# A change to a kernel

A Trainium2 kernel in Tile. Each change is traced through the code before it is run; then its result is given, and at the end why.

## The inputs

From the reference program:

~~~python
D_MODEL = 1024
BATCH = 1
SEQ = 1024
DEPTH = 1
DEC_BATCH = 8
DEC_SEQ = 8
PAST_LEN = 8192
PAGE_SIZE = 128
SGU_WIDTH = D_MODEL
SGU_GROUPS = 4
SGU_CHUNK = 128
MLSTM_WIDTH = D_MODEL
MLSTM_HEADS = 4
MLSTM_DK = MLSTM_WIDTH // MLSTM_HEADS
MLSTM_DV = MLSTM_WIDTH // MLSTM_HEADS
MLSTM_CHUNK = 128
POOL_WIDTH = D_MODEL
POOL_WINDOWS = (2, 4, 8, 16)
POOL_GROUPS = 4
POOL_BUF = 15
N_BRANCH = 3
EPS = 1e-6
IN_SIZES = (N_BRANCH * D_MODEL, SGU_WIDTH, SGU_WIDTH, SGU_WIDTH,
            MLSTM_WIDTH, MLSTM_WIDTH, MLSTM_WIDTH, MLSTM_WIDTH, MLSTM_WIDTH,
            MLSTM_HEADS, MLSTM_HEADS, POOL_WIDTH, POOL_WIDTH)
N_IN = sum(IN_SIZES)
kernel_name = "gated_sgu_mlstm_pool_decoder_step"
_first_inputs = setup_inputs
_narrow_inputs = setup_inputs
~~~

The reference program's inputs, by name, type and shape:

~~~text
x_prompt: float32 [1, 1024, 1024]
x_sample: float32 [8, 8, 1024]
c_prompt: float32 [1, 1024]
c_sample: float32 [8, 1024]
state_mlstm_C: float32 [1, 8, 4, 256, 256]
state_mlstm_n: float32 [1, 8, 4, 256]
state_mlstm_m: float32 [1, 8, 4]
state_pool: float32 [1, 8, 15, 1024]
w_mod: float32 [1, 1024, 3072]
b_mod: float32 [1, 3072]
norm_g: float32 [1, 1024]
w_in: float32 [1, 1024, 13320]
b_if: float32 [1, 8]
sgu_ln_g: float32 [1, 1024]
sgu_ln_b: float32 [1, 1024]
w_sgu: float32 [1, 4, 128, 128]
b_sgu: float32 [1, 4, 128]
mlstm_norm_g: float32 [1, 1024]
w_pool: float32 [1, 4, 256, 256]
pool_scale: float32 [1, 1024]
w_br_a: float32 [1, 1024, 1024]
w_br_b: float32 [1, 1024, 1024]
w_br_c: float32 [1, 1024, 1024]
w_out: float32 [1, 1024, 1024]
final_norm_g: float32 [1024]
~~~

## The kernel

This version passes the check below. Parts that the changes do not touch are left out, as marked.

~~~python
import numpy as np
import concourse.bacc as bacc
import concourse.bass as bass
import concourse.tile as tile
from concourse import mybir
from concourse.bass_utils import run_bass_kernel_spmd
F32 = mybir.dt.float32
F32R = mybir.dt.float32r
AF = mybir.ActivationFunctionType
ALU = mybir.AluOpType
PSUM = bass.MemoryType.PSUM
DRAM = bass.MemoryType.DRAM
D = 1024
TP = 1024
NB = 8
TS = 64
T = TP + TS
NH = 4
KT = 8
EPS = 1e-6
# ... lines 21 to 27 left out
PW = 264
HT = 272
MG7 = 5
PACE = 1.5
class Stream:
# ... lines 33 to 41 left out
        self.live = 0
# ... lines 43 to 46 left out
    def add(self, src, cols=256, seven=False):
# ... lines 48 to 55 left out
    def raw(self, name):
        self.live += 1
        return self.kb.wraw.tile([128, 528], F32, tag="raw", name=self.kb.nm(name))
    def load(self):
        if self.nload >= len(self.loads):
            return
        p, q = self.loads[self.nload]
        t = p["raw"][q] = self.raw("raw")
        if p["seven"]:
            kh, f = ((0, 0), (0, 1), (1, 1), (1, 0))[q]
            self.kb.nc.sync.dma_start(t[:, :512], p["src"][kh, f])
        else:
            c = p["cols"]
            self.kb.nc.sync.dma_start(t[:, : 2 * c].rearrange("p (k c) -> p k c", c=c), p["src"][:, q * 2 : q * 2 + 2, :])
        self.nload += 1
    def fetch(self, want):
        while self.nload < min(want, len(self.loads)):
            if self.live >= self.RAW - 1 and self.nload >= self.steps[self.nprep][2]:
                p, j, _ = self.steps[self.nprep]
# ... lines 75 to 77 left out
    def flush(self):
        if self.pending is not None:
            lo, src, hi = self.pending
            self.pending = None
            self.kb.V.tensor_tensor(out=lo, in0=src, in1=hi.bitcast(F32), op=ALU.subtract)
    def step(self):
# ... lines 84 to 89 left out
        raw = p["raw"]
        n = 512 if p["seven"] else 2 * p["cols"]
        V = kb.V
# ... lines 93 to 110 left out
        hi, lo = (kb.wsp.tile([128, 528], F32R, tag="u", name=kb.nm(x))[:, :n] for x in ("whi", "wlo"))
# ... lines 112 to 124 left out
        if self.pending is not None and any(self.pending[0] is u[1] for u in p["u"][:n]):
# ... lines 126 to 132 left out
class Builder:
# ... lines 134 to 138 left out
        self.V = tc.nc.vector
        self.A = tc.nc.scalar
        self.G = tc.nc.gpsimd
        self.PE = tc.nc.tensor
        self.S = tc.nc.sync
# ... lines 144 to 149 left out
    def nm(self, s):
        self.uid += 1
        return f"{s}_{self.uid}"
    def slot(self, shape, dt=F32, name="s"):
        n = int(np.prod(shape[1:]))
        assert n <= SW, shape
        t = self.slots.tile([128, SW], dt, tag="s", name=self.nm(name))
        v = t[: shape[0], :n]
        if len(shape) == 3:
            v = v.rearrange("p (a b) -> p a b", b=shape[2])
        elif len(shape) == 4:
            v = v.rearrange("p (a b c) -> p a b c", b=shape[2], c=shape[3])
        return v
    def ps(self):
        return self.psum.tile([128, 512], F32, tag="ps", name=self.nm("ps"))
    def const(self, shape, name, dt=F32):
        return self.consts.tile(shape, dt, name=name)
    def cload(self, key, shape=None, src=None):
        src = self.i[key] if src is None else src
        t = self.const(list(shape or src.shape), "c_" + key)
        self.S.dma_start(t, src)
        return t
    def split(self, src, hi, lo):
        self.A.copy(hi, src)
        self.V.tensor_tensor(out=lo, in0=src, in1=hi.bitcast(F32), op=ALU.subtract)
# ... lines 175 to 181 left out
        self.V.scalar_tensor_tensor(out=t, in0=y, scalar=-0.5, in1=x, op0=ALU.mult, op1=ALU.mult)
        self.V.tensor_tensor(out=t, in0=t, in1=y, op=ALU.mult)
        self.V.scalar_tensor_tensor(out=y, in0=t, scalar=1.5, in1=y, op0=ALU.add, op1=ALU.mult)
# ... lines 185 to 202 left out
    def prep_some(self, panel, u, total):
        self.st.flush()
        want = -(-NQ * (u + 2) // max(1, total - 1))
        nxt = self.st.queue.index(panel) + 1
# ... lines 207 to 246 left out
    def a_panel(self, panel, acts, stack, evac, cols=256, order=range(9)):
# ... lines 248 to 250 left out
        for u, t in enumerate(order):
            p = self.ps()
            if t < 8:
                ts = slice(t * 128, t * 128 + 128)
                for k in range(KT):
                    ah, al = acts[k]
                    for j, (a, w) in enumerate(((ah, 0), (ah, 1), (al, 0))):
                        self.PE.matmul(p[:, :cols], a[:, ts], part(panel, w, k, cs),
                                       start=(k == 0 and j == 0), stop=(k == KT - 1 and j == 2))
# ... lines 260 to 262 left out
            else:
                for k in range(KT):
                    for j in range(2):
                        self.PE.matmul(p[:, :cols], stack[:, k, :], part(panel, j, k, cs),
                                       start=(k == 0 and j == 0), stop=(k == KT - 1 and j == 1))
                r = self.tmp.tile([64, PW], F32, tag="smp", name=self.nm("smp"), bufs=2)
                self.A.copy(r[:, :cols], p[64:128, :cols])
# ... lines 270 to 275 left out
    def seven(self, panel, B, evac, scale=None):
        V, A, PE, st = self.V, self.A, self.PE, self.st
        bank = {}
        for x, ns in (("p", (1, 2)), ("y", (5, 3)), ("x", (6,)), ("z", (7, 4))):
            t = self.pairs.tile([128, 2, 512], F32, tag=x, name=self.nm(x))
# ... lines 281 to 283 left out
        def temp(name):
            return self.tmp.tile([128, 2 * HT], F32, tag="tt", name=self.nm(name), bufs=5).rearrange("p (g n) -> p g n", g=2)
# ... lines 286 to 290 left out
        for i, n in enumerate(self.ORDER):
            st.need(panel, i + 1)
            wh, wl = panel["u"][i]
            for g in range(2):
                gs = slice(g * HT, g * HT + HT)
                for j in range(4):
                    bh, bl = B[n][j]
                    ks = slice(j * 128, j * 128 + 128)
                    for m, (w, b) in enumerate(((wh, bh), (wh, bl), (wl, bh))):
                        PE.matmul(bank[n][:, g, :HT], w[:, ks], b[:, gs], start=(n in (1, 5, 6, 7) and j == 0 and m == 0),
                                  stop=(j == 3 and m == 2), skip_group_check=True)
            st.units -= 1
            if n == 1:
                u = temp("u")
                if scale is None:
                    A.copy(u, cut(1))
# ... lines 307 to 324 left out
            for _ in range(2):
# ... lines 326 to 331 left out
    def build(self):
        tc = self.tc
        with (
            tc.tile_pool(name="consts", bufs=1) as self.consts,
            tc.tile_pool(name="wraw", bufs=Stream.RAW) as self.wraw,
            tc.tile_pool(name="wsp", bufs=2 * Stream.UNITS) as self.wsp,
            tc.tile_pool(name="tmp", bufs=3) as self.tmp,
            tc.tile_pool(name="slots", bufs=34) as self.slots,
            tc.tile_pool(name="dram", bufs=1, space=DRAM) as self.dram,
# ... lines 341 to 345 left out
    def body(self):
        i = self.i
        self.st = st = Stream(self)
# ... lines 349 to 368 left out
        self.vd = self.dtile([T, D], "vd")
        self.od = self.dtile([T, D], "od")
        self.zd = [self.dtile([128, T], f"zd{f}") for f in range(8)]
        self.uzd = self.dtile([8, 128, T], "uzd")
        self.vad = self.dtile([T, D], "vad")
# ... lines 374 to 380 left out
        self.gated = self.dtile([9, D], "gated")
        tc = self.tc
        with tc.tile_pool(name="psumA", bufs=8, space=PSUM) as self.psum:
            self.start()
        with tc.tile_pool(name="pairs", bufs=1, space=PSUM) as self.pairs:
            self.seven_panels()
        with tc.tile_pool(name="psumB", bufs=8, space=PSUM) as self.psum:
            self.inputs_of_mixers()
            self.merge_gates()
            self.finish()
    def start(self):
        i, V, A, G, PE, S = self.i, self.V, self.A, self.G, self.PE, self.S
        smp = slice(TP, T)
        bview = lambda ap: ap.rearrange("p (b j) -> p b j", j=8)
        bcol = lambda ap: ap.unsqueeze(2).to_broadcast([128, 8, 8])
        cnt = {}
# ... lines 397 to 403 stand in the diff
            n = nxt("ml")
            raws[n] = [self.slot([128, 4, 256], name="ss") for _ in range(2)]
            for j in range(2):
                S.dma_start(raws[n][j], i["w_mod"][panels[n]][:, 4 * j : 4 * j + 4, :])
        def x_load():
            k = nxt("xl")
            xs[k] = self.slot([128, T], name="x")
            S.dma_start(xs[k], i["xT"][k])
        cT = self.const([128, KT, 9], "cT")
        S.dma_start(cT, i["cT"])
        bmod = self.cload("bmodT")
        ng = self.cload("norm_gT")
        zero = self.zero = self.const([128, 64], "zero")
        G.memset(zero, 0.0)
        def keep_warm(n=4):
            p = self.ps()
            for _ in range(n):
                PE.matmul(p[:64, :64], zero, zero, start=True, stop=True)
        keep_warm(20)
        self.mhalf = self.const([128, 16], "mhalf")
# ... lines 424 to 450 stand in the diff
                if n < 4:
# ... lines 452 to 470 stand in the diff
            hi = self.slot([128, T], F32R, name="xhi")
            A.activation(hi[:, :TP], x[:, :TP], AF.Copy, scale=am[:, k, 0:1])
            V.tensor_tensor(out=bview(x[:, smp]), in0=bview(x[:, smp]), in1=bcol(am[:, k, 1:9]), op=ALU.mult)
            A.copy(hi[:, smp], x[:, smp])
            xsp[k] = [hi, None]
        def x_low():
            k = nxt("xlo")
            x = xs[k]
            hi = xsp[k][0]
            lo = xsp[k][1] = self.slot([128, T], F32R, name="xlo")
            V.scalar_tensor_tensor(out=lo[:, :TP], in0=x[:, :TP], scalar=am[:, k, 0:1], in1=hi[:, :TP].bitcast(F32),
                                   op0=ALU.mult, op1=ALU.subtract)
            V.tensor_tensor(out=lo[:, smp], in0=x[:, smp], in1=hi[:, smp].bitcast(F32), op=ALU.subtract)
        def mms(part):
            n = nxt(part)
            w, k = (w0, w1)[n // KT], n % KT
            if part == "high" and k == 0:
                sums.append([self.ps() for _ in range(6)])
            ah, al = xsp[k]
            for u in range(6):
                f, (g0, m) = u // 3, GROUPS[u % 3]
                fs = slice(f * 128, f * 128 + 128)
                for j, (ww, a) in enumerate(((1, al),) if part == "low" else ((1, ah), (0, ah))):
                    PE.matmul(sums[-1][u][:, :m], self.st.part(w, 1 - ww, k, fs), a[:, g0 : g0 + m],
                              start=(k == 0 and part == "high" and j == 0), stop=(k == KT - 1 and part == "low"))
# ... lines 496 to 507 stand in the diff
            b = nxt("rr")
            t0, t1 = ((0, 4), (4, 9))[b]
            ps = [self.ps() for _ in range(-(-(t1 - t0) // 4))]
            for t in range(t0, t1):
                m = 128 if t < 8 else 64
                o = (t - t0) % 4 * 128
                PE.matmul(ps[(t - t0) // 4][:, o : o + m], rs[:m, t : t + 1].to_broadcast([m, 128]), self.ident[:m, :m],
                          start=True, stop=True)
            for q, p in enumerate(ps):
                o = (t0 + 4 * q) * 128
                n = min(t1 * 128, o + 512, T) - o
                A.copy(rb[0][:, o : o + n], p[:, :n])
        def h_scale():
            k = nxt("hs")
            x = xs[k]
            V.scalar_tensor_tensor(out=x[:, :TP], in0=x[:, :TP], scalar=am[:, k, 0:1], in1=rb[0][:, :TP], op0=ALU.mult,
                                   op1=ALU.mult)
            V.tensor_tensor(out=x[:, smp], in0=x[:, smp], in1=rb[0][:, smp], op=ALU.mult)
            V.tensor_tensor(out=bview(x[:, smp]), in0=bview(x[:, smp]), in1=bcol(sm[:, k, 1:9]), op=ALU.add)
        def h_make():
            k = nxt("hm")
            x = xs[k]
# ... lines 530 to 532 left out
            self.split(x, hh, hl)
            self.h.append((hh, hl))
# ... lines 535 to 537 left out
        def shift_split():
            self.scs2 = self.slot([128, KT, 64], F32R, name="scs2")
            V.tensor_copy(self.scs2, zero.unsqueeze(1).to_broadcast([128, KT, 64]))
            A.copy(self.scs2[:, :, 0:9], sm)
            V.tensor_tensor(out=self.scs2[:, :, 32:41], in0=sm, in1=self.scs2[:, :, 0:9].bitcast(F32), op=ALU.subtract)
        def shift_mm():
            w = (w0, w1)[nxt("sh")]
            p = self.ps()
            for k in range(KT):
                for j in range(2):
                    PE.matmul(p[:64, :256], self.scs2[:, k, :], self.st.part(w, j, k, slice(0, 256)),
                              start=(k == 0 and j == 0), stop=(k == KT - 1 and j == 1))
            t = self.tmp.tile([64, PW], F32, tag="smp", name=self.nm("smp"), bufs=2)
            A.copy(t[:, :256], p[:64, :256])
            turned.append(t)
            self.st.units -= 4
        def shift_turn():
            t = turned.pop(0)
            p = self.ps()
            for j in range(2):
                PE.matmul(p[:, j * 16 : j * 16 + 9], t[:, j * 128 : j * 128 + 128], self.sel, start=True, stop=True)
            r = self.tmp.tile([128, 2, 9], F32, tag="sw", name=self.nm("sw"), bufs=2)
            V.tensor_copy(r, p[:, 0:32].rearrange("p (f x) -> p f x", x=16)[:, :, 0:9])
            sw.append(r)
        def raw_rows():
            r = [self.slot([128, T], name="row") for _ in range(2)]
            for u in range(6):
# ... lines 565 to 570 left out
                else:
                    A.copy(d, sums[-1][u][:, :n])
            rows.append(r)
        def finish_rows(n):
            shift_turn()
            yield
            for f in range(2):
                r = rows[n][f]
                if n == 0:
                    V.tensor_tensor(out=r, in0=r, in1=rb[0], op=ALU.mult)
                A.activation(r[:, :TP], r[:, :TP], AF.Identity, bias=sw[n][:, f, 0:1])
                V.tensor_tensor(out=bview(r[:, smp]), in0=bview(r[:, smp]), in1=bcol(sw[n][:, f, 1:9]), op=ALU.add)
                G.dma_start(self.qd[2 * n + f], r)
                yield
            rows[n] = None
            if n == 0:
# ... lines 587 to 601 stand in the diff
        self.B = {n: [None] * 4 for n in range(1, 8)}
        self.t2 = {}
        self.t4 = {}
        self.side = [finish_rows(0), finish_rows(1)] + [self.gen_factors(j) for j in range(4)]
        self.pace = 2
        self.b_panel(self.pan["q", 2], self.h, self.evac_rows(2, self.qd))
        while len(self.side) > 2:
            self.advance(self.side)
# ... lines 610 to 616 left out
        self.xs = None
        self.pace = 1
    def gen_factors(self, j):
        V, A = self.V, self.A
        W = 2 * HT
        a, b = self.xs.pop(j), self.xs.pop(j + 4)
        a0, a1, b0, b1 = a[:, :W], a[:, W:], b[:, :W], b[:, W:]
        V.tensor_tensor(out=a0, in0=a1, in1=a0, op=ALU.subtract)
        V.tensor_tensor(out=a1, in0=b1, in1=a1, op=ALU.subtract)
        yield
        V.tensor_tensor(out=b1, in0=b1, in1=a0, op=ALU.subtract)
        V.tensor_tensor(out=b0, in0=b0, in1=b1, op=ALU.subtract)
        yield
        t13 = [self.slot([128, T], F32R, name="t13") for _ in range(2)]
        self.split(a, *t13)
        yield
        if j % 2 == 0:
            self.t2[j // 2] = [self.slot([128, T], F32R, name="t2") for _ in range(2)]
        half = slice((j % 2) * W, (j % 2) * W + W)
        t2 = [t[:, half] for t in self.t2[j // 2]]
        self.split(b1, *t2)
        self.t4[j] = b0
        lo, up = slice(0, W), slice(W, T)
        both = lambda t, s: tuple(x[:, s] for x in t)
        self.B[1][j] = both(self.h[j], lo)
        self.B[2][j] = both(self.h[j + 4], lo)
        self.B[3][j] = both(self.h[j + 4], up)
        self.B[4][j] = both(self.h[j], up)
        self.B[5][j] = both(t13, lo)
# ... lines 646 to 648 left out
    def put_t4(self, j):
        self.split(self.t4.pop(j), *self.B[4][j])
    def seven_panels(self):
        V, A, G, S = self.V, self.A, self.G, self.S
        W = 2 * HT
        view = lambda t: t.rearrange("p (g n) -> p g n", g=2)
        for nm_, n in self.SEVEN:
            if nm_ != "za":
                rows = {}
            def row(f, t, rows=rows):
                if f not in rows:
                    rows[f] = [self.slot([128, T], name="row"), 0]
# ... lines 661 to 665 left out
            def evac(f, t, src, nm_=nm_):
                d = row(f, t)
                if nm_ == "k":
                    if (f, t) == (0, 0):
                        A.mul(d, src, 0.0625)
                    else:
                        A.copy(d, src)
# ... lines 673 to 678 left out
                else:
                    x = self.tmp.tile([128, W], F32, tag="tt", name=self.nm("ev"), bufs=5)
# ... lines 681 to 690 left out
        self.hs = self.slot([128, KT, 128], F32R, name="hstack")
        for k in (4, 5, 6, 7, 0, 1, 2, 3):
            hh, hl = self.h[k]
            A.copy(self.hs[:, k, 0:64], hh[:, TP:T].bitcast(F32))
            G.tensor_copy(self.hs[:, k, 64:128], hl[:, TP:T].bitcast(F32))
        self.B = None
    def evac_rows(self, n, dst):
        st = {}
        def evac(f, g, ps):
            g0, w = GROUPS[g]
            if f not in st:
                st[f] = [self.slot([128, T], name="row"), 0]
            self.A.copy(st[f][0][:, g0 : g0 + w], ps)
            st[f][1] += 1
            if st[f][1] == 3:
                self.G.dma_start(dst[2 * n + f], st.pop(f)[0])
        return evac
    def gen_gate(self):
        i, V, S, PE = self.i, self.V, self.S, self.PE
        row = self.slot([9, D], name="gate")
        ga = self.const([128, KT, 9], "ga")
        def load(n):
            if n == 4:
                return None
            w = [self.slot([128, 4, 256], name="wg") for _ in range(2)]
            for j in range(2):
                S.dma_start(w[j], i["w_mod"][8 + n][:, j * 4 : j * 4 + 4, :])
            return w
        nxt = load(0)
        yield
        for n in range(4):
            w, nxt = nxt, load(n + 1)
            p = self.ps()
            for j in range(2):
                for k in range(KT):
                    PE.matmul(p[:, j * 16 : j * 16 + 9], w[k // 4][:, k % 4, j * 128 : j * 128 + 128], self.sc[:, k, :],
                              start=(k == 0), stop=(k == KT - 1))
                yield
            for j in range(2):
                V.tensor_scalar(ga[:, 2 * n + j, :], p[:, j * 16 : j * 16 + 9], self.bmodg[:, 2 * n + j : 2 * n + j + 1], 0.5,
                                ALU.add, ALU.mult)
        yield
        for b in range(2):
            p = self.ps()
            for k in range(4):
                PE.transpose(p[:9, k * 128 : k * 128 + 128], ga[:, 4 * b + k, :], self.ident)
            V.tensor_copy(row[:, 512 * b : 512 * b + 512], p[:9, :512])
            yield
        self.G.dma_start(self.gated, row)
        yield
    def inputs_of_mixers(self):
        i, V, A, G, S = self.i, self.V, self.A, self.G, self.S
        self.w_sguT = self.slot([128, NH, 128], name="sgc")
        self.bsgu = self.slot([128, 8, 128], name="bsgu")
        S.dma_start(self.w_sguT, i["w_sguT"])
        self.w_sguS = self.cload("w_sguS")
        cm = self.slot([128, 128], name="keep")
        S.dma_start(cm, i["keep"])
        cms = self.slot([64, 64], name="keepS")
        S.dma_start(cms, i["keepS"])
        for j in range(2):
            S.dma_start(self.bsgu.rearrange("p (g j) t -> p g j t", j=2)[:, :, j, :], i["b_sgu"].partition_broadcast(128))
        self.maskp = self.cload("maskp")
        self.masks = self.cload("masks")
        self.bmodg = self.cload("bmodgT")
        self.bmask = self.cload("bmask")
        self.bif = self.cload("b_ifT")
        self.sm0 = self.cload("state_mT")
        self.n0 = self.cload("state_nT")
        self.ngc = self.cload("mnorm_gT")
        self.psc = self.cload("pool_scaleT")
        self.invc = self.const([128, NH, 16], "invc")
        S.dma_start(self.invc, i["invcnt"].partition_broadcast(128))
        for g in range(NH):
            V.tensor_tensor(out=self.w_sguT[:, g, :], in0=self.w_sguT[:, g, :], in1=cm, op=ALU.mult)
            V.tensor_tensor(out=self.w_sguS[:, g, :], in0=self.w_sguS[:, g, :], in1=cms, op=ALU.mult)
# ... lines 767 to 772 left out
        self.gsb = self.const([128, 9, 8], "gsb")
        for n in range(4):
            self.a_panel(self.pan["v", n], self.h, self.hs, self.evac_tok(n, self.vd, "copy"),
# ... lines 776 to 781 left out
    def evac_tok(self, n, dst, kind):
        V, A = self.V, self.A
        st = {}
        def evac(t, src):
# ... lines 786 to 790 left out
            if kind == "copy":
                if m == 64:
                    V.tensor_copy(out, v)
                else:
                    A.copy(out, v)
# ... lines 796 to 799 left out
            if src.shape[1] > 256:
                A.copy(self.gsb[:m, t, :], src[:, 256:264])
# ... lines 802 to 808 left out
    def gen_sgu(self):
        i, V, A, G, PE, S = self.i, self.V, self.A, self.G, self.PE, self.S
        lg = self.slot([128, D], name="lng")
        lb = self.slot([128, D], name="lnb")
        S.dma_start(lg, i["sgu_ln_g"].partition_broadcast(128))
        S.dma_start(lb, i["sgu_ln_b"].partition_broadcast(128))
        mv = self.const([128, 9, 2], "ln_mv")
        var = self.const([128, 9], "ln_var")
        rs = self.const([128, 9], "ln_rs")
        rt = self.const([128, 9], "ln_rt")
        def load(t):
            m = 128 if t < 8 else 64
            a = self.slot([128, D], name="va")
            S.dma_start(a[:m], self.vad[t * 128 : t * 128 + m])
            return a
        def stats(t, a):
            m = 128 if t < 8 else 64
            b6 = self.tmp.tile([128, 2, 6], F32, tag="b6", name=self.nm("b6"))
# ... lines 827 to 829 left out
            V.tensor_scalar(var[:m, t : t + 1], mv[:m, t, 1:2], EPS, None, ALU.add)
            self.rsqrt_start(rs[:m, t : t + 1], var[:m, t : t + 1])
        def norm(t, a):
            m = 128 if t < 8 else 64
            self.rsqrt_end(rs[:m, t : t + 1], var[:m, t : t + 1], rt[:m, t : t + 1])
            V.tensor_scalar(a[:m], a[:m], mv[:m, t, 0:1], rs[:m, t : t + 1], ALU.subtract, ALU.mult)
# ... lines 836 to 841 left out
        def mix(t, a, b):
            m = 128 if t < 8 else 64
            p = self.ps()
            for j in range(4):
                f = 4 * b + j
                w = self.w_sguT[:, f // 2, :] if t < 8 else self.w_sguS[:, f // 2, :]
                PE.matmul(p[:, j * 128 : j * 128 + m], a[:m, f * 128 : f * 128 + 128], w, start=True, stop=True)
            return p
        def bias(t, s, b, p):
# ... lines 851 to 854 left out
            else:
                for j in range(4):
                    f = 4 * b + j
                    V.scalar_tensor_tensor(
                        out=s[:, f, :m].rearrange("p (c t) -> p c t", t=8),
                        in0=p[:, j * 128 : j * 128 + m].rearrange("p (c t) -> p c t", t=8), scalar=0.5,
                        in1=self.bsgu[:, f, 0:8].unsqueeze(1).to_broadcast([128, 8, 8]), op0=ALU.mult, op1=ALU.add)
        a, nxt = load(0), load(1)
# ... lines 863 to 866 left out
        stats(1, nxt)
# ... lines 868 to 870 left out
        for t in range(9):
            m = 128 if t < 8 else 64
            ts = slice(t * 128, t * 128 + m)
            s = self.slot([128, 8, 128], name="s")
            uz = self.slot([128, 8, 128], name="uz")
            S.dma_start(uz[:, :, :m], self.uzd[:, :, ts].rearrange("f p t -> p f t"))
            p0 = mix(t, a, 0)
            if t < 8:
                norm(t + 1, nxt)
# ... lines 880 to 882 left out
            after = load(t + 2) if t < 7 else None
            if t < 8:
                shift(t + 1, nxt)
# ... lines 886 to 888 left out
            G.dma_start(self.yd[0][:, :, ts].rearrange("f p t -> p f t"), s[:, :, :m])
            if after is not None:
                stats(t + 2, after)
            a, nxt = nxt, after
# ... lines 893 to 895 left out
    def gen_gates(self):
        i, V, A, G, PE, S = self.i, self.V, self.A, self.G, self.PE, self.S
        row = lambda nm_: self.slot([NH, T], name=nm_)
        kp, ng = row("kp"), row("ngr")
        S.dma_start(kp, i["rst"])
        S.dma_start(ng, i["rstneg"])
        ir, fr = row("ir"), row("fr")
        for which, dst in ((0, ir), (1, fr)):
            for b in range(3):
                p = self.ps()
                n = 0
                for t in range(b * 4, min(9, b * 4 + 4)):
                    m = 128 if t < 8 else 64
                    PE.transpose(p[:NH, n : n + m], self.gsb[:m, t, which * 4 : which * 4 + 4], self.ident[:m, :m])
# ... lines 910 to 913 left out
        V.scalar_tensor_tensor(out=ab, in0=fr, scalar=-1.0, in1=fr, op0=ALU.mult, op1=ALU.max)
        A.activation(ab, ab, AF.Exp, scale=-1.0)
        yield
        A.activation(ab, ab, AF.Ln, bias=1.0)
        V.scalar_tensor_tensor(out=fr, in0=fr, scalar=0.0, in1=ab, op0=ALU.min, op1=ALU.subtract)
# ... lines 919 to 922 left out
        V.tensor_tensor(out=ir, in0=ir, in1=b, op=ALU.subtract)
# ... lines 924 to 927 left out
        mc = self.const([NH, 17], "mc")
# ... lines 929 to 951 left out
        V.tensor_tensor(out=dec, in0=mc[:, :16], in1=me, op=ALU.subtract)
        A.activation(dec, dec, AF.Exp)
        G.dma_start(self.decd, dec)
        V.tensor_tensor(out=mns, in0=me[:, 8:16], in1=b[:, TP + 7 : T : 8], op=ALU.add)
# ... lines 956 to 963 left out
        V.tensor_tensor(out=b, in0=b, in1=m, op=ALU.add)
        A.activation(b, b, AF.Exp, scale=-1.0)
# ... lines 966 to 992 left out
    def pool_branch(self):
        i, V, A, G, S = self.i, self.V, self.A, self.G, self.S
# ... lines 995 to 997 left out
        for g in range(4):
# ... lines 999 to 1022 left out
            def gen_pool(g=g, w=w, pbs=pbs, pss=pss, wsl=wsl):
                pooled = {}
                gates = {}
                for f in range(2):
                    pb, sb = pbs[f], pss[f]
                    cur, cs = pb, sb
                    bufs = [self.slot([128, 16 + TP], name="pa") for _ in range(2 if w > 2 else 1)]
# ... lines 1030 to 1053 left out
                    hi = self.slot([128, T], F32R, name="phi")
                    lo = self.slot([128, T], F32R, name="plo")
# ... lines 1056 to 1083 left out
    def merge_gates(self):
        V, A, G, S = self.V, self.A, self.G, self.S
# ... lines 1086 to 1107 left out
        self.raws = []
# ... lines 1109 to 1114 left out
    def prep_load(self, x):
# ... lines 1116 to 1118 left out
        lo = self.slot([128, T], F32R, name="ylo")
        raw = lo.bitcast(F32)
        self.S.dma_start(raw, self.ybd[k] if x == 1 else self.yd[x][k])
        if x == 1:
# ... lines 1123 to 1125 left out
            raw = z
        self.raws.append((raw, lo))
    def prep_split(self, x):
        if self.raws:
            raw, lo = self.raws.pop(0)
            hi = self.slot([128, T], F32R, name="yhi")
# ... lines 1132 to 1140 left out
    def lstm_tail(self, c, m, t1, st6, den, h0=0, nh=NH):
        V, G = self.V, self.G
# ... lines 1143 to 1147 left out
        V.tensor_tensor(out=r, in0=den[:m, :nh], in1=self.cols[:m, 1, c, h0 : h0 + nh], op=ALU.max)
        V.reciprocal(r, r)
        V.tensor_tensor(out=v, in0=r, in1=r, op=ALU.mult)
        V.tensor_tensor(out=v, in0=v, in1=mv[:m, :nh, 1], op=ALU.mult)
# ... lines 1152 to 1155 left out
        V.tensor_tensor(out=rs, in0=rs, in1=r, op=ALU.mult)
# ... lines 1157 to 1159 left out
    def lstm_out(self, m, t1, t0):
        V, G, PE = self.V, self.G, self.PE
# ... lines 1162 to 1177 left out
    def gen_prompt(self):
        V, A, G, PE, S = self.V, self.A, self.G, self.PE, self.S
        C = [self.slot([128, 2, 2, 258], name="C") for _ in range(2)]
        def loads(s):
            c, hp = divmod(s, 2)
            x = dict(s=s, c=c, hp=hp, t0=c * 128)
            ts = slice(c * 128, c * 128 + 128)
# ... lines 1185 to 1218 left out
            x["ps"] = self.ps()
# ... lines 1220 to 1232 left out
            V.tensor_tensor(out=E, in0=x["ps"][:, :256].rearrange("p (h t) -> p h t", t=128), in1=E, op=ALU.mult)
# ... lines 1234 to 1285 left out
        nxt = loads(0)
# ... lines 1287 to 1291 left out
        for s in range(17):
# ... lines 1293 to 1302 left out
            if x:
                weigh(x)
                nxt = loads(s + 1) if s < 15 else None
# ... lines 1306 to 1332 left out
    def gen_sample(self):
        i, V, A, G, PE, S = self.i, self.V, self.A, self.G, self.PE, self.S
# ... lines 1335 to 1344 left out
        V.tensor_tensor(out=rb[:m, 0], in0=rb[:m, 0], in1=self.masks.unsqueeze(1).to_broadcast([m, NH, m]), op=ALU.add)
# ... lines 1346 to 1356 left out
        V.tensor_tensor(out=E[:, 1], in0=p[:m, : NH * m].rearrange("p (h t) -> p h t", t=m), in1=E[:, 0], op=ALU.mult)
# ... lines 1358 to 1401 left out
        def load(n):
            if n >= 16:
                return
            h, b2 = divmod(n, 4)
            Ct = pair[n] = self.slot([128, 2, 2, 258], name="C0")
            for b in range(2):
                S.dma_start(Ct[:, b, :, 0:256], i["state_C"][2 * b2 + b, h].rearrange("(d p) e -> p d e", p=128))
            G.tensor_copy(Ct[:, :, :, 256], self.n0[:, h, 2 * b2 : 2 * b2 + 2, :])
            G.memset(Ct[:, :, :, 257:258], 0.0)
# ... lines 1411 to 1430 left out
            u = self.tmp.tile([64, PW], F32, tag="smp", name=self.nm("smp"), bufs=2)
# ... lines 1432 to 1442 left out
        for x in range(32):
# ... lines 1444 to 1462 left out
            if bb % 2:
                G.tensor_copy(no[:, h, bb - 1 : bb + 1, :], pair.pop(x // 2)[:, :, :, 256])
                load(x // 2 + 2)
            if bb == 7:
                kms.pop(h)
# ... lines 1468 to 1483 left out
    def finish(self):
        i, V, A, G, S = self.i, self.V, self.A, self.G, self.S
# ... lines 1486 to 1490 left out
        for xi, x in enumerate((2, 0, 1)):
            for n in range(4):
                mg = {}
                def load(f, x=x, xi=xi, n=n, mg=mg):
                    mg[f] = self.slot([128, T], name="mgr")
                    S.dma_start(mg[f], self.mgd[x * 8 + 2 * n + f])
                    if xi == 2:
                        merged[2 * n + f] = self.slot([128, T], F32R, name="merged")
                        S.dma_start(merged[2 * n + f].bitcast(F32), self.merd[2 * n + f])
                def evac(f, g, ps, x=x, xi=xi, n=n, mg=mg, load=load):
                    g0, w = GROUPS[g]
                    ft = 2 * n + f
                    if f not in mg:
                        load(f)
# ... lines 1505 to 1510 left out
                    elif xi == 2:
                        lo = merged[ft]
                        d = mg[f]
                        V.tensor_tensor(out=m, in0=lo[:, g0 : g0 + w].bitcast(F32), in1=m, op=ALU.add)
                        if g == 0:
                            mh[ft] = (self.slot([128, T], F32R, name="mhi"), lo)
                        if n == 3:
                            self.split(d[:, g0 : g0 + w], mh[ft][0][:, g0 : g0 + w], lo[:, g0 : g0 + w])
                        elif g == 2:
                            self.split(d, mh[ft][0], lo)
                acts = self.acts[x]
                if n == 2 and xi == 0:
                    self.side2.append(self.prep_y(0))
                if n == 3 and xi == 1:
                    self.drain()
                    self.side2.append(self.prep_y(1))
# ... lines 1527 to 1538 left out
        acts = [mh[k] for k in range(KT)]
        mstack = self.slot([128, KT, 128], F32R, name="mstack")
        for k in range(KT):
            A.copy(mstack[:, k, 0:64], acts[k][0][:, TP:].bitcast(F32))
            A.copy(mstack[:, k, 64:128], acts[k][1][:, TP:].bitcast(F32))
        gp = self.slot([128, D], name="gp")
        S.dma_start(gp, self.gated[0].partition_broadcast(128))
        gs = self.slot([64, D], name="gs")
        for b in range(8):
            S.dma_start(gs[b * 8 : b * 8 + 8], self.gated[1 + b].partition_broadcast(8))
        fg = self.slot([128, D], name="fg")
        S.dma_start(fg, i["final_norm_g"].partition_broadcast(128))
        xo = []
        for t in range(9):
            m = 128 if t < 8 else 64
            r = self.slot([128, D], name="xo")
            S.dma_start(r[:m], i["x_tok"][t * 128 : t * 128 + m])
            xo.append(r)
        ssq = self.const([128, 9, 4], "ssq")
        fin = self.const([128, 9, 4], "fin")
        def final(t, stage):
# ... lines 1560 to 1562 left out
            if stage == 0:
                V.tensor_reduce(s, ssq[:m, t, :], mybir.AxisListType.X, ALU.add)
                V.tensor_scalar(v, s, 1.0 / D, EPS, ALU.mult, ALU.add)
# ... lines 1566 to 1577 left out
        for n in range(4):
            cs = slice(n * 256, n * 256 + 256)
            def evac(t, src, n=n, cs=cs):
# ... lines 1581 to 1586 left out
                tt = self.tmp.tile([128, 2 * HT], F32, tag="tt", name=self.nm("tt"), bufs=5)
                V.tensor_tensor(out=tt[:m, :256], in0=gt[:m, cs], in1=src, op=ALU.mult)
                V.tensor_tensor(out=x, in0=x, in1=tt[:m, :256], op=ALU.add)
                t2 = self.tmp.tile([128, 2 * HT], F32, tag="tt", name=self.nm("tt"), bufs=5)
                A.activation(t2[:m, :256], x, AF.Square, accum_out=ssq[:m, t, n : n + 1])
# ... lines 1592 to 1598 left out
_BLOCKS = (("mg", 0, 12), ("u", 3072, 4), ("va", 4096, 4), ("za", 5120, 4), ("q", 6144, 4), ("k", 7168, 4),
           ("v", 8192, 4), ("ob", 9216, 4), ("zb", 10240, 4), ("p", 11272, 4), ("zc", 12296, 4))
_PANEL = {}
_n = 0
for _name, _c0, _cnt in _BLOCKS:
    _PANEL[_name] = _n
    _n += _cnt
Builder.PANEL = _PANEL
Builder.SEVEN = tuple((b, n) for b in ("k", "zb", "zc") for n in range(4)) + tuple(
# ... lines 1608 to 1617 stand in the diff
    f = np.float32
    L = {}
    tok = np.concatenate([a["x_prompt"][0], a["x_sample"].reshape(TS, D)], 0)
    L["x_tok"] = tok
    L["xT"] = tok.T.reshape(8, 128, T)
    c = np.concatenate([a["c_prompt"], a["c_sample"]], 0)
    L["cT"] = c.T.reshape(8, 128, 9).transpose(1, 0, 2)
    wm = a["w_mod"][0]
    sel = np.zeros((64, 9), f)
    sel[np.arange(9), np.arange(9)] = 1.0
    sel[32 + np.arange(9), np.arange(9)] = 1.0
    L["sel"] = sel
    def panels(w):
        n = w.shape[1] // 256
        return w.reshape(8, 128, n, 256).transpose(2, 1, 0, 3)
    L["w_mod"] = panels(wm)
    bm = a["b_mod"][0]
    L["bmodT"] = bm[:2048].reshape(2, 8, 128).transpose(2, 0, 1)
    L["bmodgT"] = bm[2048:].reshape(8, 128).T
    feat = lambda v: v.reshape(8, 128).T
    L["norm_gT"] = feat(a["norm_g"][0])
    wi = a["w_in"][0]
    L["w_in"] = panels(np.concatenate([wi[:, c0 : c0 + 256 * n] for _, c0, n in _BLOCKS], 1))
    c0 = {b: c for b, c, _ in _BLOCKS}
    w7 = np.concatenate([wi[:, c0[b] : c0[b] + 1024] for b in ("k", "zb", "zc", "u", "za")]
                        + [wi[:, : 256 * MG7]], 1)
    L["w_in7"] = w7.reshape(2, 4, 128, 20 + MG7, 2, 128).transpose(3, 0, 4, 2, 1, 5).reshape(20 + MG7, 2, 2, 128, 512)
    v0 = np.concatenate([wi[:, 8192:8448], wi[:, 11264:11272]], 1)
    L["w_v0"] = v0.reshape(8, 128, 264).transpose(1, 0, 2)
    L["w_br"] = np.concatenate([panels(a[n][0]) for n in ("w_br_a", "w_br_b", "w_br_c")], 0)
# ... lines 1648 to 1660 left out
    L["w_pool"] = a["w_pool"][0].reshape(4, 2, 128, 256).transpose(0, 2, 1, 3)
    L["b_ifT"] = a["b_if"][0].reshape(2, NH).T
    L["state_C"] = a["state_mlstm_C"][0]
    L["state_nT"] = a["state_mlstm_n"][0].reshape(8, NH, 2, 128).transpose(3, 1, 0, 2)
    L["state_mT"] = a["state_mlstm_m"][0].T
    L["state_poolT"] = a["state_pool"][0].transpose(2, 0, 1).reshape(8, 128, 8, PB)
    L["ident"] = np.eye(128, dtype=f)
# ... lines 1668 to 1683 left out
_OUTS = {"y": (T, D), "C_p": (NH, 256, 256), "n_p": (128, NH, 2), "m_p": (NH, 1), "pool_p": (128, 8, PB),
         "C_s": (NB, NH, 256, 256), "n_s": (128, NH, 8, 2), "m_s": (NH, 8), "pool_s": (128, 8, 8, PB),
         "sgu": (TS, D)}
def kernel(**inputs):
    L = _layout(inputs)
# ... lines 1689 to 1699 left out
    return (
        g["y"][:TP].reshape(1, TP, D),
        g["y"][TP:].reshape(NB, 8, D),
        g["C_p"].reshape(1, 1, NH, 256, 256),
        g["n_p"].transpose(1, 2, 0).reshape(1, 1, NH, 256),
        g["m_p"].reshape(1, 1, NH),
        g["pool_p"].transpose(2, 1, 0).reshape(1, 1, PB, D),
        g["C_s"].reshape(1, NB, NH, 256, 256),
        g["n_s"].transpose(2, 1, 3, 0).reshape(1, NB, NH, 256),
        g["m_s"].T.reshape(1, NB, NH),
        g["pool_s"].transpose(2, 3, 1, 0).reshape(1, NB, PB, D),
        g["sgu"].reshape(1, NB, 8, D),
    )
~~~

## The check

Each version is built for the chip and then run in the instruction-level simulator with its race detector on. The run must end, and the outputs must be finite and agree with the reference within bounds. A version can fail by a data race, a semaphore race, a deadlock, NaN or inf, wrong values, a read of memory that it has not written, or a refusal by the build. The simulator fills memory that was never written with NaN and refuses most reads of bytes that still belong to an earlier tile. Tile gives a tile its slot at its first write; tiles of one tag take their slots in the order in which the code first writes them, while other ready work may be reordered; a deadlock over slots is found when the kernel is built. The race detector takes semaphore waits and drains, with what follows from them, as order. Queue order serves between TensorE's matmuls and transposes, except in the row-tile case below; on another engine it does not order a compute instruction's write after an earlier compute instruction's read, whatever the distance. It also counts as data races, when nothing orders them, two engines on one PSUM bank and 32-partition quadrant, reads included; two matmuls from different row tiles of one tiling mode into one bank and quadrant; and two Pool instructions in which different Q7 cores both read or both write the same 16 partitions, the cores being counted from each operand's start partition. A wait on an engine's compute instruction covers its earlier compute instructions. Most reads of SBUF or PSUM bytes last written under another tensor's name are refused, padding included.

## Change 1, to the kernel above

~~~diff
--- before.py
+++ after.py
@@ -397,7 +397,7 @@
         def nxt(key):
             cnt[key] = cnt.get(key, 0) + 1
             return cnt[key] - 1
-        raws, xs, sqs, xsp = {}, {}, {}, {}
+        raws, xs, toks, xsp, wsp, pmod = {}, {}, [], {}, {}, {}
         self.xs = xs
         panels = (4, 5, 6, 7, 0, 1, 2, 3)
         def mod_load():
@@ -424,27 +424,51 @@
         G.memset(self.mhalf, -0.5)
         ones = self.const([128, 1], "ones")
         G.memset(ones, 1.0)
+        scs = self.slot([128, KT, 64], F32R, name="scs")
+        V.tensor_copy(scs, zero.unsqueeze(1).to_broadcast([128, KT, 64]))
         sc = self.sc = self.const([128, KT, 9], "sc")
         A.activation(sc, cT, AF.Tanh, scale=0.5)
         V.scalar_tensor_tensor(out=sc, in0=sc, scalar=1.0, in1=cT, op0=ALU.add, op1=ALU.mult)
         V.tensor_scalar(sc, sc, 0.5, None, ALU.mult)
+        A.copy(scs[:, :, 0:9], sc)
+        V.tensor_tensor(out=scs[:, :, 32:41], in0=sc, in1=scs[:, :, 0:9].bitcast(F32), op=ALU.subtract)
         V.tensor_scalar(bmod[:, 1, :], bmod[:, 1, :], 1.0, None, ALU.add)
+        self.sel = self.cload("sel")
         am = self.const([128, KT, 9], "am")
         sm = self.const([128, KT, 9], "sm")
-        acc = []
+        ssq = self.const([128, 9], "ssqx")
+        V.memset(ssq, 1.0)
         rs = self.const([128, 9], "rs")
         w0, w1 = self.pan["q", 0], self.pan["q", 1]
         sums, rows, turned, sw, rb = [], [], [], [], []
         self.h = []
-        def mod():
+        def mod_split():
+            n, j = divmod(nxt("ms"), 2)
+            hi = self.slot([128, 4, 256], F32R, name="ssh")
+            lo = self.slot([128, 4, 256], F32R, name="ssl")
+            self.split(raws[n][j], hi, lo)
+            wsp.setdefault(n, []).append((hi, lo))
+            if j:
+                raws.pop(n)
+        def mod_mul():
             n = nxt("mm")
-            raw = raws.pop(n)
+            p = pmod[n] = self.ps()
+            w = wsp.pop(n)
+            for kk in range(KT):
+                for j in range(2):
+                    PE.matmul(p[:64, :256], scs[:, kk, :], w[kk // 4][j][:, kk % 4, :], start=(kk == 0 and j == 0),
+                              stop=(kk == KT - 1 and j == 1))
+        def mod_copy():
+            n = nxt("mc")
+            t = self.tmp.tile([64, PW], F32, tag="smp", name=self.nm("smp"), bufs=2)
+            A.copy(t[:, :256], pmod[n][:64, :256])
+            pmod[n] = t
+        def mod_turn():
+            n = nxt("mt")
+            t = pmod.pop(n)
             p = self.ps()
             for j in range(2):
-                v = p[:, j * 16 : j * 16 + 9]
-                for kk in range(KT):
-                    PE.matmul(v, raw[kk // 4][:, kk % 4, j * 128 : j * 128 + 128], sc[:, kk, :], start=(kk == 0),
-                              stop=(kk == KT - 1))
+                PE.matmul(p[:, j * 16 : j * 16 + 9], t[:, j * 128 : j * 128 + 128], self.sel, start=True, stop=True)
             for j in range(2):
                 k = 2 * (n % 4) + j
                 v = p[:, j * 16 : j * 16 + 9]
@@ -452,19 +476,16 @@
                     V.tensor_scalar(am[:, k, :], v, bmod[:, 1, k : k + 1], ng[:, k : k + 1], ALU.add, ALU.mult)
                 else:
                     V.tensor_scalar(sm[:, k, :], v, bmod[:, 0, k : k + 1], None, ALU.add)
-        def square():
-            k = nxt("sq")
-            sqs[k] = self.slot([128, T], name="sq")
-            A.activation(sqs[k], xs[k], AF.Square)
-        def square_sum():
-            k = nxt("us")
-            sq = sqs.pop(k)
-            if k == 0:
-                acc.append(self.ps())
-            for t in range(9):
-                m = 128 if t < 8 else 64
-                PE.matmul(acc[0][:m, t : t + 1], sq[:, t * 128 : t * 128 + m], ones, start=(k == 0 and t == 0),
-                          stop=(k == KT - 1), skip_group_check=True)
+        def tok_load():
+            t = nxt("tl")
+            m = 128 if t < 8 else 64
+            toks.append(self.slot([128, D], name="xt"))
+            S.dma_start(toks[t][:m], i["x_tok"][t * 128 : t * 128 + m])
+        def tok_square():
+            t = nxt("ts")
+            m = 128 if t < 8 else 64
+            A.activation(toks[t][:m], toks[t][:m], AF.Square, accum_out=ssq[:m, t : t + 1])
+            toks[t] = None
         def x_high():
             k = nxt("xh")
             x = xs[k]
@@ -496,12 +517,9 @@
             if n >= KT and part == "low":
                 xsp[k] = None
         def rms():
-            p = acc.pop()
             ms = self.const([128, 9], "ms")
             rt = self.const([128, 9], "rt")
-            V.memset(ms, 1.0)
-            V.tensor_scalar(ms[:, :8], p[:, :8], 1.0 / D, EPS, ALU.mult, ALU.add)
-            V.tensor_scalar(ms[:64, 8:9], p[:64, 8:9], 1.0 / D, EPS, ALU.mult, ALU.add)
+            V.tensor_scalar(ms, ssq, 1.0 / D, EPS, ALU.mult, ALU.add)
             self.rsqrt(rs, ms, rt)
             rb.append(self.slot([128, T], name="rb"))
         def rms_rows():
@@ -587,15 +605,14 @@
                 self.scs2 = None
                 rb.clear()
         ops = {
-            "1": mod_load, "2": x_load, "3": self.st.load, "w": keep_warm, "M": mod, "Q": square, "U": square_sum,
+            "1": mod_load, "2": x_load, "3": self.st.load, "w": keep_warm, "S": mod_split, "M": mod_mul, "C": mod_copy, "T": mod_turn, "5": tok_load, "6": tok_square,
             "H": x_high, "L": x_low, "W": self.st.step, "P": lambda: mms("high"), "R": lambda: mms("low"),
             "e": rms, "f": rms_rows, "v": h_scale, "m": h_make, "z": shift_split, "s": shift_mm, "r": raw_rows,
         }
         self.st.ahead = 1
         for n, what in enumerate((self.PLAN_0 + self.PLAN_1).replace(" ", "")):
             ops[what]()
-            if n == 5:
-                self.sel = self.cload("sel")
+            if n == 12:
                 self.ident = self.cload("ident")
         self.st.ahead = 3
         self.st.defer = True
@@ -1608,10 +1625,10 @@
     (b, n) for n in range(4) for b in ("u", "za")) + tuple(("mg", n) for n in range(MG7))
 Builder.PANEL7 = {b: 4 * n for n, b in enumerate(("k", "zb", "zc", "u", "za", "mg"))}
 Builder.PLAN_0 = (
-    "1223w 1223QQwMHHWLLw 1223UUQQMPHHWPLLRR 1223UUQQMPHHWPLLRR 13UUQQMPHHWPLLRR 13UUWPPRRe"
+    "1223w 1223wSSwMCTHHWLLw SSMC2213TPHHWPLLRR SSMC2213TPHHWPLLRR SSMC555TPHHWPLLRR 5553WPPRR5551666"
 )
 Builder.PLAN_1 = (
-    "r13WMfPR fW13MPRvm PRvmWPRvmM 33PRvm33PRvmMzs PRvmWWPRvmsWW vmr"
+    "r666SS13WPRMC 666efPRfTSS1MC vmPRT3WvmPRSS1MC vmPRT3WvmPRSSMC 3vmPRTzsvm3PRWW vmsWWvmr"
 )
 def _layout(x):
     a = {k: np.asarray(v) for k, v in x.items()}
~~~

### Trace

1. The diff, hunk by hunk.
- Hunk 1: new containers `toks`, `wsp`, `pmod`; `sqs` gone.
- Hunk 2: new slot `scs` [128,8,64] F32R; `sel` loaded earlier; const `ssq` [128,9] memset to 1.0. `mod` becomes `mod_split` (slots `ssh`, `ssl`, tag "s"), `mod_mul` (tag "ps"), `mod_copy` (tag "smp", bufs 2), `mod_turn` (tag "ps").
- Hunk 3: `square`, `square_sum` replaced by `tok_load` (slot `xt` [128,1024]) and `tok_square` (accumulates into `ssq`).
- Hunk 4: `rms` reads `ssq`; PSUM tile `acc` and the memset of `ms` gone.
- Hunk 5: new letters; `ident` loaded at n == 12.
- Hunk 6: new PLAN_0 and PLAN_1.

2. Letter counts.
- "1": five in the first five groups, one in `5551666`, then `SS13W`, `TSS1MC`, `SS1MC`. PLAN_0 gives 1 each in groups 1 to 4 (group 5 `SSMC555TPHHWPLLRR` has none) and 1 in group 6, so the first figure is corrected to four: 5. PLAN_1 gives 3. Total 8, matching `panels`.
- "S": 8 + 8 = 16. "M", "C", "T": 4 + 4 each.
- "2": 8. "5": 3+3+3 = 9. "6": 3+3+3 = 9.
- "P", "R": 8 in PLAN_0; PLAN_1 1+1+2+2+2 = 8. "v", "m": 2+2+2+2 = 8.
- "3": PLAN_0 old 6, new 5; PLAN_1 old 6, new 1+1+1+2 = 5. "W": 5 and 7 in both. The totals are 10 against 12.

3. Do ten loads starve `st.step`? The body of `step` and the end of `fetch` are left out, so the missing two loads cannot be followed. The old plan already ran 12 steps on 12 loads and the new one runs 12 steps on 10; `fetch(want)` calls up loads by itself. This stays an open risk and decides nothing.

4. Python order. Each `SS` for n needs `raws[n]`: loads 0, 1 precede SS(0), SS(1); load 2 falls in group 3 before SS(2); load 3 in group 4; load 4 in `5551666` before SS(4); loads 5, 6, 7 each follow the `SS` of n−1 and precede their own. `tok_square` t follows load t, all nine being loaded before the first "6". `e` follows the ninth "6". `ident` at n = 12: letters 0–4 `1223w`, 5–9 `1223w`, 10–12 `SSw`; its first printed reader in `start` is `f`. No missing key arises.

5. `am` and `sm` before their reads. T(n) for n < 4 writes `am[:, 2n..2n+1]` and precedes `HH` for k = 2n, 2n+1 in each group. For `sm`: T(4) in `efPRfT` writes k = 0, 1 before the first `vm`. Group `vmPRT3WvmPR`: v(0), T(5) writes 2, 3, v(1). Next: v(2), T(6), v(3). Next: v(4), T(7), `z`, v(5). `z` reads all of `sm` after T(7). Every column is written ahead of its reader.

6. `scs`. `V.tensor_copy(scs, zero...)` writes all 8×64 columns under the name `scs`; `A.copy` fills 0:9 and the subtract fills 32:41. Both inputs of the subtract start at partition 0, so the quadrant warning of the Trainium skill's "VectorE: DVE Perf Modes" does not apply. The tiles are pool tiles, so the waits are generated.

7. `mod_mul`. lhsT `scs[:, kk, :]` is [128,64] F32R, rhs `w[kk // 4][j][:, kk % 4, :]` is [128,256] F32R, output `p[:64, :256]`, 1 KiB in one bank. `wsp[n]` holds two (hi, lo) pairs, indexed by kk // 4 = 0, 1. One group of 16 matmuls, `start` on the first only. Rows 0:9 get hi·(hi+lo), rows 32:41 get lo·(hi+lo), other rows zero. `mod_turn` contracts 64 partitions with `sel`, which has ones at rows i and 32+i, giving [128,9] at columns 0 and 16. The second `start=True` clears bits only, not data, by the Trainium skill's "PSUM — Partial Sum Buffer", and nothing accumulates afterwards. Values equal the old product.

8. `ssq`. `accum_out=ssq[:m, t:t+1]` lands on bytes preset to 1.0. Does it add to them? The Trainium skill's "ScalarE activation tables" page puts the sum in the engine's accumulator, not in the destination, so the column receives the sum of squares. Even an added 1 would shift a sum near 1024 by about 0.1 %. Column 8, partitions 64:128, keeps the 1.0 from `V.memset(ssq, 1.0)`, which covers the full-tile read in `rms`. The in-place Square uses identical input and output patterns; `toks[8][:64]` is loaded on the 64 partitions it reads. Token order in `x_tok` equals that of `xT`.

9. PSUM tag "ps", 8 banks. `sums[0]` holds 6 from the first P to `r`. Group 3: M takes p, C frees it, T takes one, then P opens 6. Group 4: 6 + M = 7, C frees, T = 7. In PLAN_1 `r` frees `sums[0]`, P opens `sums[1]`; first `f` takes 1, second `f` takes 2, reaching 8, both released by their own `A.copy`. T(4) after that needs only those copies. `s` takes 1. With `acc` gone the peak is 8, with no cycle.

10. Tag "smp", 2 slots. C(n) is consumed by T(n) before C(n+1). T(7) precedes the first `s`, so the two `turned` tiles find both slots free.

11. Tag "s", 34 slots, counted in program order; `xsp` stays live until the second R pass.
- Group 2: `scs` 1, raws 4, xs 4 = 9; SS +4 −2, M −4 gives 7; HH, LL give 11.
- Group 3: SS 13, M 9, `221` 13, HHLL 17.
- Group 4: SS 19, M 15, `221` 19, HHLL 23.
- Group 5: SS 25, M 21, `555` 24, HHLL 28.
- Group 6: `555` 31, `555` 34, then `1` asks for two more: 36.
The count exceeds 34 in program order.

12. Is that a deadlock? The 35th and 36th tiles, `raws[4]`, wait for a free slot. The squares of toks 0–8 need no slot and for data depend only on their loads and the memset, and the scheduler may move ready work ahead where the code does not fix an engine's order. They release up to nine slots. With all nine gone: 25 + raws 2 = 27; `r` rows 29; SS(4) needs 4 with raws(4) released stepwise, peak about 32, then 31; load 5 gives 33; R(8) 31; M(4) 27. The first-write order of the tag never waits on a release that itself needs a later slot.

13. The rest of PLAN_1. `rb` +1 at the first `f`: 28, R(9) 26; SS(5) 28, load 6 30, M 26. Each `m` adds 2 (its slot lines are left out), each R frees 2. SS(6) 28, load 7 30, M 26; SS(7) 28, M 24 and `scs` is released, 23. `z` +1, final `r` +2. All stay below 34. Slots older than the plan, if any, come from lines left out; the margin at the peak of 33 is one.

14. Space and removed waits. New consts are 36 bytes a partition; [128,1024] and [128,4,256] fit a slot that holds T = 1088. The removed `square_sum` and memset ordered only `acc` and `ms`; `ms` is now written whole by one instruction.

15. Weighing. No fault certain on every schedule was found. The possible ones, ranked: a slot deadlock at `5551666`, and the two fewer stream loads of step 3. The riskiest new access is the write of `raws[4]` as 35th live tile; it is closed by `tok_square`, whose `A.activation(toks[t][:m], ...)` needs no slot and frees one. The forecast is a pass.

Verdict before the run: it passes the check (chance of passing: 70 in 100).

### Result

The version deadlocked.

~~~text
DeadlockException: Deadlock detected!
Tile row_101_632 (needed by I-636, InstTensorCopy from kernel.py::588) is waiting for a slot of tag 's' of pool 'slots' (bufs=34); all of that tag's slots are held by row_100_631, scs_2_170, ss_98_624, ss_99_625, x_11_205, x_12_207, x_36_305, x_37_307, x_5_190, x_60_407, x_61_409, x_6_192, xhi_23_255, xhi_24_259, xhi_48_338, xhi_49_342, xhi_66_434, xhi_67_438, xhi_82_526, xhi_83_530, xlo_27_267, xlo_28_270, xlo_52_362, xlo_53_365, xlo_70_458, xlo_71_461, xlo_87_552, xlo_88_555, xt_89_570, xt_90_572, xt_91_574, xt_95_618, xt_96_620, xt_97_622.
Tile ps_116_665 (needed by I-676, InstMatmult from kernel.py::515) is waiting for a slot of tag 'ps' of pool 'psumA' (bufs=8); all of that tag's slots are held by ps_111_660, ps_112_661, ps_113_662, ps_114_663, ps_115_664, ps_45_323, ps_46_324, ps_47_325.
If the tiles on a line above must be live at the same time, raise bufs= for their tag or give some of them another tag.
  line 1713, in kernel: with tile.TileContext(nc) as tc:
~~~

## Trying a fix

The 34 holders of tag "s" are `scs`, eight x, sixteen xhi and xlo, six xt, two ss and row_100. The second line, for ps_116, follows: the row_101 copies have not emptied ps_45 to ps_47. Step 11 noticed the excess, but step 12 emptied all nine `toks` before `r`. In the code only three squares precede `r`: 25 + 6 + 2 = 33, so its two rows make 35. The other six squares stand behind `r` in PLAN_1. They are A instructions, and `raw_rows` also has `A.copy(d, ...)`; likely a copy into row_101 stands ahead of them on that engine. A repair can put the freeing squares before the demand. Moving only three leaves 32 at `SS`, whose four tiles make 35 before its second raw goes, so all six must move.

~~~diff
--- before.py
+++ after.py
@@ -1629,5 +1629,5 @@
 )
 Builder.PLAN_1 = (
-    "r666SS13WPRMC 666efPRfTSS1MC vmPRT3WvmPRSS1MC vmPRT3WvmPRSSMC 3vmPRTzsvm3PRWW vmsWWvmr"
+    "666666rSS13WPRMC efPRfTSS1MC vmPRT3WvmPRSS1MC vmPRT3WvmPRSSMC 3vmPRTzsvm3PRWW vmsWWvmr"
 )
 def _layout(x):
~~~

After nine squares 27 slots are held; `r` makes 29, `SS` 32 at its peak, then 31 without the old raws, and load 5 makes 33. R(8) and M(4) bring 27, and later peaks stay lower. The rows can then empty the first `sums`, so the second six fit in eight banks. `e` still follows the ninth square. Left-out slot use after the plan and the two fewer stream loads remain the risks; a pass is likelier than not. Chance of passing: 80 in 100.

The patched version passed the check.

The run confirms that moving the squares ahead of `r` is enough and that ten stream loads suffice. The patch cures the fault for the check; it was not run on a chip. It gives up writing the first rows among the squares. "so all six must move" is too strong: by the same count, one of the six ahead of `r` and four more ahead of `SS` keep the tag at 34, and the ninth square may stay where it was, ahead of `e`. That order was not run. The copy "ahead of them on that engine" was a guess at left-out lines: the message places the waiting `InstTensorCopy` at a line that is left out, above the printed `A.copy`, and the run does not show why the squares stayed behind. The patched plan still writes the `1` for `raws[4]` ahead of the last nine squares' letters, at a count of 36 in code order, so that request still relies on squares being moved ahead, as it did in the failed run.

## Why change 1 failed

The rule is the check's: tiles of one tag get their slots in code order, and other ready work only may move ahead. A slot that the code frees after the request can therefore not be counted on where the freeing instruction may stand behind a write of the waiting tile on its engine. The original kernel has no `xt` tiles, and PLAN_0 wrote every `U`, which drops a `sq`, before PLAN_1 began with `r`.

On a chip. The build stops while the instructions are being ordered, so no program exists and nothing reaches a chip.

The trace in hindsight. Step 11 found an overflow and step 12 dismissed it: "They release up to nine slots. With all nine gone: 25 + raws 2 = 27; `r` rows 29". It assumed that all nine squares are moved ahead, where the check says only that ready work may be. The dismissal held for `raws[4]`, a load on the Sync queue, but it was never tested for the rows. Step 12's counts fit the patched version, where all nine squares do precede `r`.

Step 9's "`r` frees `sums[0]`" and "no cycle" treated tag "ps" alone; three banks depended on a slot of tag "s". Step 12's last sentence is false as well: the two `ss` tiles go only once `SS` has written tiles that come later in the tag's order, and the next `P` and `R`, which would free an `xhi`, waited on banks that needed the second row.

Step 15 placed the slot risk at `raws[4]` and called it closed, while the allocation that failed is the second row at `r`. Its other risk, ten "3" loads against twelve, did not come true: the patched version keeps ten and passed.

To carry over. When a change adds tiles to a shared pool tag, carry the live count in code order through every later allocation, and do not count on a release that the code writes after the allocation that needs it where the freeing instruction may stand behind that allocation's writes on its engine. Check too whether PSUM tiles wait on that slot for their evacuation.
